# Reordering of the opening phase: memory-norm statistics, value scaling and key scaling moved behind the x scaling, splitting and first products

A Trainium2 kernel in Tile, reviewed for correctness before it was run.

## The reference

~~~python
import jax, jax.numpy as jnp
from jax import lax
import numpy as np
D_MODEL = 2048
BATCH = 1
SEQ = 512
DEPTH = 1
DEC_BATCH = 1
DEC_SEQ = 32
PAST_LEN = 128
CHUNK = 64
MEM_LEN = 256
RET_HEADS = 8
RET_HEAD_DIM = 128
RET_WIDTH = RET_HEADS * RET_HEAD_DIM
GMLP_GROUPS = 4
GMLP_GROUP_DIM = 128
GMLP_WIDTH = GMLP_GROUPS * GMLP_GROUP_DIM
GMLP_CHUNK = 128
XA_HEADS = 4
XA_HEAD_DIM = 128
XA_WIDTH = XA_HEADS * XA_HEAD_DIM
MIX_WIDTH = RET_WIDTH + GMLP_WIDTH + XA_WIDTH
IN_WIDTH = 4 * RET_WIDTH + 3 * GMLP_WIDTH + 2 * XA_WIDTH
ROPE_BASE = 10000.0
EPS = 1e-6
kernel_name = "hybrid_retention_gmlp_memxattn_stream_step"
def rmsnorm(x, g):
    x32 = x.astype(jnp.float32)
    y = x32 * lax.rsqrt(jnp.mean(x32 * x32, axis=-1, keepdims=True) + EPS)
    return (y * g.astype(jnp.float32)).astype(x.dtype)
def layernorm(x, g):
    x32 = x.astype(jnp.float32)
    mu = jnp.mean(x32, axis=-1, keepdims=True)
    var = jnp.mean(jnp.square(x32 - mu), axis=-1, keepdims=True)
    return ((x32 - mu) * lax.rsqrt(var + EPS) * g.astype(jnp.float32)).astype(x.dtype)
def rope(x, pos):
    dh = x.shape[-1]
    inv_freq = ROPE_BASE ** (-jnp.arange(0, dh, 2, dtype=jnp.float32) / dh)
    ang = pos.astype(jnp.float32)[:, None] * inv_freq[None, :]
    cos = jnp.cos(ang)[None, :, None, :]
    sin = jnp.sin(ang)[None, :, None, :]
    x32 = x.astype(jnp.float32)
    x1, x2 = x32[..., : dh // 2], x32[..., dh // 2:]
    return jnp.concatenate([x1 * cos - x2 * sin, x1 * sin + x2 * cos], axis=-1)
def retention_block(q, k, v, S0, log_gamma):
    L = q.shape[1]
    idx = jnp.arange(L, dtype=jnp.float32)
    diff = idx[:, None] - idx[None, :]
    causal = diff >= 0
    decay = jnp.where(causal[None], jnp.exp(log_gamma[:, None, None] * jnp.where(causal, diff, 0.0)[None]), 0.0)
    scores = jnp.einsum('bihd,bjhd->bhij', q, k) * decay[None]
    o_intra = jnp.einsum('bhij,bjhe->bihe', scores, v)
    q_decay = jnp.exp(log_gamma[None, :] * (idx[:, None] + 1.0))
    o_cross = jnp.einsum('bihd,bhde->bihe', q, S0) * q_decay[None, :, :, None]
    k_decay = jnp.exp(log_gamma[None, :] * (L - 1.0 - idx[:, None]))
    S_new = jnp.exp(log_gamma * L)[None, :, None, None] * S0 + jnp.einsum(
        'bjhd,bjhe->bhde', k * k_decay[None, :, :, None], v)
    return o_intra + o_cross, S_new
def retention_forward(q, k, v, S0, log_gamma):
    B, L, H, Dh = q.shape
    blk = CHUNK if L % CHUNK == 0 else L
    n = L // blk
    def to_blocks(t):
        return jnp.moveaxis(t.reshape(B, n, blk, H, t.shape[-1]), 1, 0)
    def step(S, qkv):
        qb, kb, vb = qkv
        o, S_next = retention_block(qb, kb, vb, S, log_gamma)
        return S_next, o
    S_final, o = lax.scan(step, S0.astype(jnp.float32), (to_blocks(q), to_blocks(k), to_blocks(v)))
    o = jnp.moveaxis(o, 0, 1).reshape(B, L, H, v.shape[-1])
    return o, S_final
def head_groupnorm(o, g):
    mu = jnp.mean(o, axis=-1, keepdims=True)
    var = jnp.mean(jnp.square(o - mu), axis=-1, keepdims=True)
    B, L, H, D = o.shape
    return ((o - mu) * lax.rsqrt(var + EPS)).reshape(B, L, H * D) * g.astype(jnp.float32)
def memory_kv(mem, g_mem, w_mem_kv):
    B, M, _ = mem.shape
    kv = rmsnorm(mem, g_mem) @ w_mem_kv
    mk, mv = jnp.split(kv, 2, axis=-1)
    return mk.reshape(B, M, XA_HEADS, XA_HEAD_DIM), mv.reshape(B, M, XA_HEADS, XA_HEAD_DIM)
def hybrid_layer(x, pos, S0, mem_k, mem_v, g_norm, w_in, g_ret, g_gmlp, w_s, b_s, w_out):
    B, L, _ = x.shape
    h = rmsnorm(x, g_norm)
    proj = h @ w_in
    cuts = [RET_WIDTH, 2 * RET_WIDTH, 3 * RET_WIDTH, 4 * RET_WIDTH,
            4 * RET_WIDTH + GMLP_WIDTH, 4 * RET_WIDTH + 2 * GMLP_WIDTH, 4 * RET_WIDTH + 3 * GMLP_WIDTH,
            4 * RET_WIDTH + 3 * GMLP_WIDTH + XA_WIDTH]
    rq, rk, rv, rg, gu, gv, gg, aq, ag = jnp.split(proj, cuts, axis=-1)
    rq = rope(rq.reshape(B, L, RET_HEADS, RET_HEAD_DIM), pos)
    rk = rope(rk.reshape(B, L, RET_HEADS, RET_HEAD_DIM), pos) * (RET_HEAD_DIM ** -0.5)
    rv = rv.reshape(B, L, RET_HEADS, RET_HEAD_DIM).astype(jnp.float32)
    log_gamma = jnp.log(1.0 - 2.0 ** (-5.0 - jnp.arange(RET_HEADS, dtype=jnp.float32)))
    ro, S_new = retention_forward(rq, rk, rv, S0, log_gamma)
    ro = head_groupnorm(ro, g_ret).astype(x.dtype) * jax.nn.silu(rg)
    gv_n = layernorm(gv, g_gmlp)
    blk = GMLP_CHUNK if L % GMLP_CHUNK == 0 else L
    n = L // blk
    vb = gv_n.reshape(B, n, blk, GMLP_GROUPS, GMLP_GROUP_DIM)
    w_mask = jnp.tril(w_s[:, :blk, :blk])
    s = jnp.einsum('gij,bnjgc->bnigc', w_mask, vb) + b_s[:, :blk].T[None, None, :, :, None]
    go = gu * s.reshape(B, L, GMLP_WIDTH) * jax.nn.silu(gg)
    aq = aq.reshape(B, L, XA_HEADS, XA_HEAD_DIM).astype(jnp.float32)
    sc = jnp.einsum('blhd,bmhd->bhlm', aq, mem_k.astype(jnp.float32)) * (XA_HEAD_DIM ** -0.5)
    p = jax.nn.softmax(sc, axis=-1)
    ao = jnp.einsum('bhlm,bmhd->blhd', p, mem_v.astype(jnp.float32)).reshape(B, L, XA_WIDTH)
    ao = ao.astype(x.dtype) * jax.nn.silu(ag)
    out = x + jnp.concatenate([ro, go, ao], axis=-1) @ w_out
    return out, S_new, gv_n
def setup_inputs(seed: int = 0) -> dict:
    key = jax.random.key(seed)
    ks = jax.random.split(key, 20)
    f32 = jnp.float32
    nrm = lambda k, shape, scale: jax.random.normal(k, shape, f32) * scale
    return {
        "x_prompt": nrm(ks[0], (BATCH, SEQ, D_MODEL), 1.0),
        "x_sample": nrm(ks[1], (DEC_BATCH, DEC_SEQ, D_MODEL), 1.0),
        "mem_prompt": nrm(ks[2], (BATCH, MEM_LEN, D_MODEL), 1.0),
        "state_ret": nrm(ks[3], (DEPTH, DEC_BATCH, RET_HEADS, RET_HEAD_DIM, RET_HEAD_DIM), 0.5),
        "cache_mem_k": nrm(ks[4], (DEPTH, DEC_BATCH, MEM_LEN, XA_HEADS, XA_HEAD_DIM), 1.0),
        "cache_mem_v": nrm(ks[5], (DEPTH, DEC_BATCH, MEM_LEN, XA_HEADS, XA_HEAD_DIM), 1.0),
        "g_norm": 1.0 + nrm(ks[6], (DEPTH, D_MODEL), 0.02),
        "w_in": nrm(ks[7], (DEPTH, D_MODEL, IN_WIDTH), D_MODEL ** -0.5),
        "g_ret": 1.0 + nrm(ks[8], (DEPTH, RET_WIDTH), 0.02),
        "g_gmlp": 1.0 + nrm(ks[9], (DEPTH, GMLP_WIDTH), 0.02),
        "w_s": nrm(ks[10], (DEPTH, GMLP_GROUPS, GMLP_CHUNK, GMLP_CHUNK), GMLP_CHUNK ** -0.5),
        "b_s": 1.0 + nrm(ks[11], (DEPTH, GMLP_GROUPS, GMLP_CHUNK), 0.02),
        "g_mem": 1.0 + nrm(ks[12], (DEPTH, D_MODEL), 0.02),
        "w_mem_kv": nrm(ks[13], (DEPTH, D_MODEL, 2 * XA_WIDTH), D_MODEL ** -0.5),
        "w_out": nrm(ks[14], (DEPTH, MIX_WIDTH, D_MODEL), MIX_WIDTH ** -0.5),
        "g_final": 1.0 + nrm(ks[15], (D_MODEL,), 0.02),
    }
def reference(x_prompt, x_sample, mem_prompt, state_ret, cache_mem_k, cache_mem_v,
              g_norm, w_in, g_ret, g_gmlp, w_s, b_s, g_mem, w_mem_kv, w_out, g_final):
    b_p, l_p, _ = x_prompt.shape
    l_s = x_sample.shape[1]
    pos_p = jnp.arange(l_p, dtype=jnp.int32)
    pos_s = PAST_LEN + jnp.arange(l_s, dtype=jnp.int32)
    hp, hs = x_prompt, x_sample
    sp_list, mk_list, mv_list, ss_list, vs_list = [], [], [], [], []
    for l in range(DEPTH):
        mk, mv = memory_kv(mem_prompt, g_mem[l], w_mem_kv[l])
        S0p = jnp.zeros((b_p, RET_HEADS, RET_HEAD_DIM, RET_HEAD_DIM), jnp.float32)
        hp, Sp, _ = hybrid_layer(hp, pos_p, S0p, mk, mv, g_norm[l], w_in[l], g_ret[l],
                                 g_gmlp[l], w_s[l], b_s[l], w_out[l])
        hs, Ss, vs = hybrid_layer(hs, pos_s, state_ret[l], cache_mem_k[l], cache_mem_v[l],
                                  g_norm[l], w_in[l], g_ret[l], g_gmlp[l], w_s[l], b_s[l], w_out[l])
        sp_list.append(Sp)
        mk_list.append(mk)
        mv_list.append(mv)
        ss_list.append(Ss)
        vs_list.append(vs)
    y_prompt = rmsnorm(hp, g_final)
    y_sample = rmsnorm(hs, g_final)
    return (y_prompt, y_sample, jnp.stack(sp_list), jnp.stack(mk_list), jnp.stack(mv_list),
            jnp.stack(ss_list), jnp.stack(vs_list))
_first_inputs = setup_inputs
def setup_inputs(seed=0):
    import zlib
    import numpy as np
    out = dict(_first_inputs(seed))
    spreads = {}
    factors = {}
    for name, (base, spread) in spreads.items():
        noise = np.random.default_rng([zlib.crc32(name.encode()), seed]).standard_normal(out[name].shape)
        drawn = base * np.exp(spread * noise) if base else spread * noise
        out[name] = __import__('jax').numpy.asarray(drawn.astype(out[name].dtype))
    for name, factor in factors.items():
        out[name] = (out[name] * factor).astype(out[name].dtype)
    return out
_narrow_inputs = setup_inputs
def setup_inputs(seed=0):
    out = dict(_narrow_inputs(seed))
    wider = {'g_ret': 9.13, 'g_gmlp': 3.22, 'b_s': 11.68, 'g_mem': 3.26, 'g_final': 3.09}
    for name, times in wider.items():
        mean = out[name].mean()
        out[name] = (mean + times * (out[name] - mean)).astype(out[name].dtype)
    return out
_drawn_inputs = setup_inputs
def setup_inputs(seed=0):
    import zlib
    import numpy as np
    out = dict(_drawn_inputs(seed))
    spreads = {}
    factors = {}
    for name, (base, spread) in spreads.items():
        noise = np.random.default_rng([zlib.crc32(name.encode()), seed]).standard_normal(out[name].shape)
        drawn = base * np.exp(spread * noise) if base else spread * noise
        out[name] = __import__('jax').numpy.asarray(drawn.astype(out[name].dtype))
    for name, factor in factors.items():
        out[name] = (out[name] * factor).astype(out[name].dtype)
    return out
~~~

## The kernel before

This version passed the check below.

Parts that the change does not touch are left out, as marked.

~~~python
from contextlib import ExitStack
from itertools import chain, zip_longest
import concourse.bass as bass
import concourse.tile as tile
from concourse import mybir
from concourse._compat import with_exitstack
F32 = mybir.dt.float32
F32R = mybir.dt.float32r
AF = mybir.ActivationFunctionType
ALU = mybir.AluOpType
AX = mybir.AxisListType
P = 128
D = 2048
KT = 16
TP = 512
TS = 32
T = TP + TS
TH = T // 2
RH = 8
GG = 4
XH = 4
MEM = 256
EPS = 1e-6
DH = 128
KS = 8
GAMMA = [1.0 - 2.0 ** (-5.0 - h) for h in range(RH)]
C_RQ, C_RK, C_RV, C_RG = 0, 1024, 2048, 3072
C_GU, C_GV, C_GG, C_AQ, C_AG = 4096, 4608, 5120, 5632, 6144
PAIRS = ([(f"xa{h}", C_AQ + h * P, C_AG + h * P) for h in range(XH)]
# ... lines 30 to 32 left out
NO = 8
CAT = (["xa0", "xa1", "xa2", "xa3", "r4", "r5", "g0", "g2"] + ["r0", "r1", "r2", "r3", "r6", "r7", "g1", "g3"])
ORDER = [n for n, _, _ in PAIRS] + [f"o{i}" for i in range(NO)]
K_ID, K_TRI, K_KA, K_KD, K_KS, K_QD, K_QD2, K_COS, K_SIN, K_ALL = (
    0, 128, 256, 264, 272, 280, 288, 296, 840, 1384)
G_MEM, G_NORM, G_RET, G_FIN, G_ALL = 0, KT, 2 * KT, 2 * KT + RH, 3 * KT + RH
# ... lines 39 to 62 left out
def step_kernel(ctx: ExitStack, tc: tile.TileContext, a, o):
    nc = tc.nc
    fixed = [True]
    def put(instruction):
        if fixed[0]:
            tc.keep_in_program_order(instruction)
    def copy(out, in_, scale=1.0):
        put(nc.scalar.activation(out=out, in_=in_, func=AF.Copy, scale=scale))
    def tt(out, in0, in1, op):
# ... lines 72 to 76 left out
    const = ctx.enter_context(tc.tile_pool(name="const", bufs=1))
    wp = ctx.enter_context(tc.tile_pool(name="wp", bufs=3))
    ap = ctx.enter_context(tc.tile_pool(name="ap", bufs=1))
    dp = ctx.enter_context(tc.tile_pool(name="dp", bufs=1, space=bass.MemoryType.DRAM))
    pmm = ctx.enter_context(tc.tile_pool(name="pmm", bufs=2, space=bass.MemoryType.PSUM))
    psm = ctx.enter_context(tc.tile_pool(name="psm", bufs=2, space=bass.MemoryType.PSUM))
    ct = const.tile([P, K_COS], F32, name="ct")
    gall = const.tile([P, G_ALL], F32, name="gall")
    gm, gn = gall[:, G_MEM:G_MEM + KT], gall[:, G_NORM:G_NORM + KT]
    gret, gfin = gall[:, G_RET:G_RET + RH], gall[:, G_FIN:G_FIN + KT]
    mhalf = const.tile([P, 8], F32, name="mhalf")
    ones = const.tile([P, P], F32, name="ones")
    ident = ct[:, K_ID:K_ID + P]
    tri = ct[:, K_TRI:K_TRI + P]
    cat = [dp.tile([P, 2, KS, TH], F32, name=f"cat{i}") for i in range(2)]
    cats = {b: dp.tile([P, KS, TH], F32, name=f"cat{b}") for b in ("S1", "S2", "S3", "S4")}
# ... lines 93 to 97 left out
    def acc(tag, name):
        return pmm.tile([P, 512], F32, tag=tag, name=name)
    def small(name):
        return psm.tile([P, 1024], F32, tag="sm", name=name)
# ... lines 102 to 110 left out
    A = {}
    def new_block(b, name):
        at = "S3" if b == "21" else b
        if b == "S4":
            t = ap.tile([P, 2, KS, TH], F32R, tag="S4", name=f"{name}S4")
            A[b] = [t[:, 0], t[:, 1]]
        else:
            A[b] = [ap.tile([P, KS, TH], F32R, tag=f"{at}{u}", name=f"{name}{b}{u}") for u in "hl"]
        return A[b]
    def raw_weight(name):
        return wp.tile([P, KS, 2, P], F32, tag="raw", name=name, bufs=3)
    def unit(name, shape=None):
        shape = shape or [P, KS, P]
        return (wp.tile(shape, F32R, tag="whi", name=f"h_{name}", bufs=3), wp.tile(shape, F32R, tag="wlo", name=f"l_{name}", bufs=3))
    W = {}
    def load_half(i, half):
        if i < len(ORDER):
            w = W.setdefault(ORDER[i], {})
            if half not in w:
                if i + half == 0:
                    w[half] = ap.tile([P, KS, 2, P], F32, tag="S3h", name="wxa0_0")
# ... lines 132 to 134 left out
    def sources(name, key):
        w = W[name]
        r1, r2 = w[0], w[1]
        if key == "t2":
            tt(r1[:, :, 0, :], r1[:, :, 1, :], r1[:, :, 0, :], ALU.subtract)
            w["T2"] = wp.tile([P, KS, P], F32, tag="tmp", name=f"{name}T2", bufs=1)
# ... lines 141 to 145 left out
        if key == "t3":
            tt(r1[:, :, 1, :], r2[:, :, 1, :], r1[:, :, 1, :], ALU.subtract)
            return r1[:, :, 1, :]
        return {"11": r1[:, :, 0, :], "12": r1[:, :, 1, :], "21": r2[:, :, 0, :], "22": r2[:, :, 1, :],
                "t4": r2[:, :, 0, :]}[key]
    SEVEN = ("11", "21", "t2", "t1", "t3", "22", "t4")
    FOUR = {"xa0": (), "o0": ("11", "12", "21", "22"),
# ... lines 153 to 155 left out
    def begin():
        if len(begun) < len(units):
# ... lines 158 to 161 left out
            u = unit(f"{name}{key}")
            copy(u[0], src)
            begun.append((src, u))
    def ahead():
        if done[0] < len(units):
            if done[0] == len(begun):
                begin()
            name, key = units[done[0]]
            src, u = begun[done[0]]
            tt(u[1], src, u[0].bitcast(F32), ALU.subtract)
            W[name][key] = u
            done[0] += 1
            begin()
    def multiply(ps, w, x, start, middle=None):
        for k in range(KS):
            if middle and k == 3:
                middle()
            for j, (ww, xx) in enumerate(((w[0], x[0]), (w[0], x[1]), (w[1], x[0]))):
                matmul(ps[:, 0:TH], lhsT=ww[:, k, :], rhs=xx[:, k, :], start=start and k == 0 and j == 0,
                                 stop=k == KS - 1 and j == 2, skip_group_check=True)
    def product(ps, name, key, b, start, middle=None):
        ahead()
        multiply(ps, W[name][key], A[b], start, middle)
    def part(name):
        return wp.tile([P, TH], F32, tag="part", name=name, bufs=3)
    def project(name, make, other=iter(()), drain=True):
        i = ORDER.index(name)
        load_half(i + 1, 0)
        x0 = make(f"{name}_0")
        y, x = acc("Y", f"{name}y"), acc("X", f"{name}x")
        product(y, name, "11", "11", True)
        u1 = part(f"{name}u1")
        copy(u1, y[:, 0:TH])
        next(other, None)
        product(x, name, "21", "12", True)
        tt(x0[:, 0:TH], u1, x[:, 0:TH], ALU.add)
        next(other, None)
        product(y, name, "t2", "S2", False)
        u2 = part(f"{name}u2")
        copy(u2, y[:, 0:TH])
        next(other, None)
        z = acc("X", f"{name}z")
        product(z, name, "t1", "S1", True)
        p5 = part(f"{name}p5")
        copy(p5, z[:, 0:TH])
        next(other, None)
        product(y, name, "t3", "S3", False)
        x1 = make(f"{name}_1")
        tt(x1[:, TH:T], p5, y[:, 0:TH], ALU.add)
        load_half(i + 1, 1)
        next(other, None)
        product(z, name, "22", "S4", False)
        tt(x1[:, 0:TH], u2, z[:, 0:TH], ALU.add)
        next(other, None)
        product(y, name, "t4", "22", False)
        copy(x0[:, TH:T], y[:, 0:TH])
        if drain:
            for _ in other:
# ... lines 220 to 224 left out
    def silu2(x, th):
        put(nc.scalar.activation(out=th, in_=x, func=AF.Tanh, scale=0.5))
        stt(x, th, 1.0, x, ALU.add, ALU.mult)
    def token_sums(ps, at, x, tiles, start, stop):
        for i, (t0, t1) in enumerate(tiles):
            matmul(ps[0:t1 - t0, at + i:at + i + 1], lhsT=x[:, t0:t1], rhs=ones[:, 0:1], start=start and i == 0, stop=stop,
                             skip_group_check=True)
    def token_factors(sums, name):
        n, m = sums.shape
        r = const.tile([P, 8], F32, tag="factors", name=name, bufs=2)
        put(nc.vector.tensor_scalar(out=r[0:n, 0:m], in0=sums, scalar1=1.0 / D, scalar2=EPS, op0=ALU.mult, op1=ALU.add))
        rsqrt(r[0:n, 0:m], r[0:n, 0:m], n)
        return r
    def diagonals(r, n, m, pool, name):
        d = pool.tile([n, m, n], F32, name=name)
        tt(d, ident[0:n, 0:n].unsqueeze(1).to_broadcast([n, m, n]), r[0:n, 0:m].unsqueeze(2).to_broadcast([n, m, n]),
           ALU.mult)
        return d
    def to_all_partitions(ps, d):
        n, m, _ = d.shape
        for i in range(0, m, 4):
            k = min(4, m - i)
            matmul(ps[:, i * n:(i + k) * n], lhsT=ones[0:n, :], rhs=d[0:n, i:i + k].rearrange("p i t -> p (i t)"),
                   start=True, stop=True)
    nc.scalar.dma_start(out=gall, in_=a["gains"])
    nc.vector.memset(mhalf, -0.5)
    nc.vector.memset(ones, 1.0)
    warm = small("warm")
    for _ in range(11):
        matmul(warm[:, 0:P], lhsT=ones, rhs=ones, start=True, stop=True)
    def plain(name, end, between):
        ps = {}
        for j, (k, c, g) in enumerate(((0, 0, 0), (0, 1, 0), (0, 1, 1), (0, 0, 1), (1, 0, 0), (1, 1, 0), (1, 1, 1), (1, 0, 1))):
            if j % 2 == 0:
                ahead()
            if k == 0:
                ps[c, g] = acc("YX"[j % 2], f"{name}p{j}")
# ... lines 262 to 265 left out
    with tc.tile_pool(name="mkv", bufs=1, reuse_waits="tile") as mkv, ExitStack() as ctx_x:
        mkT_p = mkv.tile([P, XH, MEM], F32, name="mkT_p")
        mv_p = mkv.tile([P, 2, 512], F32, name="mv_p")
        pb = ctx_x.enter_context(tc.tile_pool(name="pb", bufs=1, reuse_waits="tile"))
        with tc.tile_pool(name="pa", bufs=1, reuse_waits="tile") as pa:
            mem = [ap.tile([P, KS, MEM], F32, tag=f"12{u}", name=f"mem{u}") for u in "hl"]
            mm = [[ap.tile([P, KS, MEM], F32R, tag=f"S{2 - i}{u}", name=f"mm{i}{u}") for u in "hl"] for i in range(2)]
            rm_bc = pa.tile([P, MEM], F32, name="rm_bc")
            r_bc = pa.tile([P, T], F32, name="r_bc")
            xk = [ap.tile([P, 2, KS, TH], F32, tag="S4", name="x0"), pb.tile([P, 2, KS, TH], F32, name="x1")]
            ssx = pa.tile([P, 6], F32, name="ssx")
            def load_mem(k0, k1):
                nc.sync.dma_start(out=mem[k0 // KS][:, k0 % KS:k0 % KS + k1 - k0], in_=a["mem"][:, k0:k1])
            def load_x(k0, k1):
                nc.sync.dma_start(out=xk[k0 // KS][:, :, k0 % KS:k0 % KS + k1 - k0], in_=a["xH"][:, :, k0:k1])
            def load_kv(which, q, pieces=1, tag=None):
                if tag:
                    r = ap.tile([P, 4, 512], F32, tag=tag, name=f"{which}{q}")
                else:
                    r = wp.tile([P, 4, 512], F32, tag="raw", name=f"{which}{q}", bufs=3)
                n = 4 // pieces
                for u in range(0, 4, n):
                    if which == "wk" and q == 0:
                        load_mem(u, u + n)
                    nc.sync.dma_start(out=r[:, u:u + n].rearrange("p k c -> p (k c)"),
                                      in_=a[which][q, :, u * 512:(u + n) * 512])
                return r
            def unit_kv(name, src):
                u = unit(name, [P, 2, 512])
                split(u[0], u[1], src)
                return u
            def halve(x, k):
                while k > 1:
                    k //= 2
# ... lines 300 to 302 left out
            def load_tokens(t):
                n = tokens(t)
                if t < 4:
                    xt[t] = ap.tile([P, D], F32, tag=("S3h", "S3l", "11h", "11l")[t], name=f"xt{t}")
                    nc.sync.dma_start(out=xt[t], in_=a["x"][t * P:t * P + n])
                else:
                    xt[t] = (wp.tile([TS, D // 2], F32, tag="tmp", name="xt4a", bufs=1),
                             const.tile([TS, D // 2], F32, tag="cs", name="xt4b"))
                    for i, x in enumerate(xt[t]):
                        nc.sync.dma_start(out=x, in_=a["x"][t * P:t * P + n, i * D // 2:(i + 1) * D // 2])
            def square_x(t):
                if t < 4:
                    put(nc.scalar.activation(out=xt[t], in_=xt[t], func=AF.Square, accum_out=ssx[:, t:t + 1]))
                else:
                    for i, x in enumerate(xt[t]):
                        put(nc.scalar.activation(out=x, in_=x, func=AF.Square, accum_out=ssx[0:TS, t + i:t + i + 1]))
                    tt(ssx[0:TS, t:t + 1], ssx[0:TS, t:t + 1], ssx[0:TS, t + 1:t + 2], ALU.add)
            def block(b, src):
                hi, lo = new_block(b, "A")
                for k in range(0, KS, 4):
                    u = slice(k, k + 4)
                    split(hi[:, u], lo[:, u], src[:, u])
            mem_tiles = token_tiles(0, MEM)
            wk = [load_kv("wk", 0, 2)]
            load_mem(4, 8)
# ... lines 328 to 334 left out
            wv = [load_kv("wv", 0, 1, "22l")]
            nc.sync.dma_start(out=ct, in_=a["table"][:, 0:K_COS])
            load_tokens(4)
            load_tokens(2)
# ... lines 339 to 350 left out
            def square_mem(u, n):
                i, ks = u // 4, slice(u % 4 * 2, u % 4 * 2 + 2 * n)
                put(nc.scalar.activation(out=mem[i][:, ks], in_=mem[i][:, ks], func=AF.Square))
            def key_unit(u):
                i, k0 = u // 4, u % 4 * 2
                if u < 8:
                    w, src = unit(f"k{u}", [P, 2, 512]), wk[u // 2][:, u % 2 * 2:u % 2 * 2 + 2]
                    if u:
                        copy(w[0], src)
                    for k in (k0, k0 + 1):
                        copy(mm[i][0][:, k], mem[i][:, k], scale=gm[:, KS * i + k:KS * i + k + 1])
                    if not u:
                        copy(w[0], src)
                    tt(w[1], src, w[0].bitcast(F32), ALU.subtract)
                    for k in (k0, k0 + 1):
                        stt(mm[i][1][:, k], mem[i][:, k], gm[:, KS * i + k:KS * i + k + 1], mm[i][0][:, k].bitcast(F32),
                            ALU.mult, ALU.subtract)
                    ku[u] = w
                if u in (2, 4):
                    square_mem(u - 2, 2)
            vu = {}
            def value_unit(v):
                if v < 8:
                    vu[v] = unit_kv(f"v{v}", wv[v // 2][:, v % 2 * 2:v % 2 * 2 + 2])
            kps = [acc(tag, f"k{h}") for h, tag in enumerate("YXYX")]
            key_unit(0)
            for u in range(8):
                key_unit(u + 1)
                if u == 4:
                    part0 = halve(mem[0], KS)
                elif u == 6:
                    square_x(0)
                    value_unit(0)
                    square_x(1)
                elif u == 7:
                    value_unit(1)
                    square_x(4)
                for k in range(2 * u, 2 * u + 2):
                    for h in range(XH):
                        for j, (wi, mi) in enumerate(((0, 0), (1, 0), (0, 1))):
                            matmul(kps[h][:, 0:MEM], lhsT=ku[u][wi][:, k - 2 * u, h * P:(h + 1) * P],
                                   rhs=mm[k // KS][mi][:, k % KS], start=k + j == 0, stop=k == KT - 1 and j == 2)
            vps = small("vps")
            def value(v, part=None):
                for k in range(2 * v, 2 * v + 2) if part is None else (2 * v + part,):
                    for m in range(2):
                        for j, (mi, wi) in enumerate(((0, 0), (0, 1), (1, 0))):
                            matmul(vps[:, m * 512:(m + 1) * 512],
                                   lhsT=mm[k // KS][mi][:, k % KS, m * P:(m + 1) * P], rhs=vu[v][wi][:, k - 2 * v],
                                   start=(k == 0 and j == 0), stop=(k == KT - 1 and j == 2))
            def scale_x(i, k0, k1):
                for k in range(k0, k1):
                    stt(xk[i][:, :, k], xk[i][:, :, k], gn[:, KS * i + k:KS * i + k + 1], halves(r_bc), ALU.mult, ALU.mult)
            def split_x(i, k0, k1):
                if k0 == 0:
                    new_block(f"1{i + 1}", "A")
                h = A[f"1{i + 1}"]
                split(h[0][:, k0:k1], h[1][:, k0:k1], xk[i][:, 0, k0:k1])
            value_unit(2)
            value(0)
            square_x(2)
            value_unit(3)
            value(1)
            square_x(3)
            value_unit(4)
            r = token_factors(ssx[:, 0:5], "r")
            value(2)
            square_mem(4, 2)
            d = diagonals(r, P, 5, pa, "r_d")
            value_unit(5)
            value(3)
            value(4, 0)
            ps = small("r_ps")
            to_all_partitions(ps, d)
            copy(r_bc, ps[:, 0:T])
            value(4, 1)
            square_mem(6, 2)
            scale_x(0, 0, 4)
            value_unit(6)
            for h in range(XH):
                copy(mkT_p[:, h], kps[h][:, 0:MEM])
            value(5)
            scale_x(0, 4, 8)
            value_unit(7)
            part1 = halve(mem[1], KS)
            value(6)
            ps = small("rm_ps")
            token_sums(ps, 512, part0, mem_tiles, True, False)
            token_sums(ps, 512, part1, mem_tiles, False, True)
            rm = token_factors(ps[:, 512:514], "rm")
            split_x(0, 0, 4)
            split_x(0, 4, 8)
            value(7)
            d = diagonals(rm, P, 2, pa, "rm_d")
            for m in range(2):
                copy(mv_p[:, m], vps[:, m * 512:(m + 1) * 512], scale=rm[:, m:m + 1])
            first = const.tile([P, 2, T], F32, tag="cs", name="Xxa0")
            pair = first[:, 0, :], first[:, 1, :]
            (h11, h21), (h12, h22) = ((x[:, 0], x[:, 1]) for x in xk)
            fps = {}
            def first_products(i, c, g):
                if i == 0:
                    fps[c, g] = acc("YX"[c], f"xa0p{c}{g}")
                for k in range(KS):
                    matmul(fps[c, g][:, 0:TH], lhsT=W["xa0"][i][:, k, c, :], rhs=xk[i][:, g, k],
                           start=i + k == 0, stop=i * k == KS - 1)
                if i:
                    copy(pair[c][:, g * TH:(g + 1) * TH], fps[c, g][:, 0:TH])
            load_half(1, 0)
            load_half(1, 1)
            first_products(0, 0, 1)
            to_all_partitions(ps, d)
            copy(rm_bc, ps[:, 0:MEM])
            scale_x(1, 0, 4)
            first_products(0, 1, 1)
            scale_x(1, 4, 8)
            for h in range(XH):
                tt(mkT_p[:, h], mkT_p[:, h], rm_bc, ALU.mult)
            ahead()
            first_products(0, 0, 0)
            nc.sync.dma_start(out=o["cache_k"], in_=mkT_p)
            split_x(1, 0, 4)
            split_x(1, 4, 8)
            first_products(0, 1, 0)
            tt(h11, h11, h21, ALU.subtract)
            tt(h21, h21, h22, ALU.add)
            block("22", h22)
            first_products(1, 0, 1)
            first_products(1, 1, 1)
            tt(h22, h22, h11, ALU.subtract)
            block("S2", h22)
            ahead()
            first_products(1, 0, 0)
            block("S1", h21)
            nc.sync.dma_start(out=o["cache_v"].rearrange("(m p) c -> p m c", p=P), in_=mv_p)
            first_products(1, 1, 0)
            def last_sums():
                block("S3", h11)
                yield
                tt(h12, h12, h22, ALU.subtract)
                yield
                block("S4", h12)
                put(nc.vector.tensor_scalar(out=gret, in0=gret, scalar1=0.5, scalar2=None, op0=ALU.mult))
                yield
            sums_left = last_sums()
        with tc.tile_pool(name="px", bufs=1, reuse_waits="tile") as px:
            def attend(h, aq, sg):
                hs = slice(h * P, (h + 1) * P)
                mkT_s = px.tile([P, MEM], F32, tag="mk", name=f"mk{h}")
                nc.sync.dma_start(out=mkT_s, in_=a["ck"][:, h])
                silu2(sg, px.tile([P, T], F32, tag="th", name=f"xth{h}"))
                yield
                pr = px.tile([P, 5, MEM], F32, tag="pr", name=f"pr{h}")
                st = px.tile([P, 3, 5], F32, tag="st", name=f"st{h}", bufs=2)
                for (t0, t1) in ((0, 4), (4, 5)):
                    n = tokens(t0)
                    ps = small(f"sc{h}_{t0}")
                    for t in range(t0, t1):
                        matmul(ps[0:n, (t - t0) * MEM:(t - t0 + 1) * MEM],
                                         lhsT=aq[:, t * P:t * P + n], rhs=mkT_p[:, h] if t < 4 else mkT_s, start=True, stop=True)
                    put(nc.vector.tensor_reduce(
                        out=st[0:n, 0, t0:t1],
                        in_=ps[0:n, 0:(t1 - t0) * MEM].rearrange("p (t m) -> p t m", m=MEM),
                        axis=AX.X, op=ALU.max, negate=True))
                    put(nc.vector.tensor_scalar(out=st[0:n, 0, t0:t1], in0=st[0:n, 0, t0:t1], scalar1=DH ** -0.5,
                                            scalar2=None, op0=ALU.mult))
                    for t in range(t0, t1):
                        put(nc.scalar.activation(out=pr[0:n, t, :], in_=ps[0:n, (t - t0) * MEM:(t - t0 + 1) * MEM],
                                             func=AF.Exp, bias=st[0:n, 0, t:t + 1], scale=DH ** -0.5,
                                             accum_out=st[0:n, 1, t:t + 1]))
                    put(nc.vector.reciprocal(out=st[0:n, 2, t0:t1], in_=st[0:n, 1, t0:t1]))
                    put(nc.vector.tensor_scalar(out=st[0:n, 2, t0:t1], in0=st[0:n, 2, t0:t1], scalar1=0.5, scalar2=None,
                                                op0=ALU.mult))
                    for t in range(t0, t1):
                        copy(pr[0:n, t, :], pr[0:n, t, :], scale=st[0:n, 2, t:t + 1])
                yield
                yield
                mv_s = px.tile([P, 2, P], F32, tag="mk", name=f"mv{h}")
                nc.sync.dma_start(out=mv_s, in_=a["cv"][:, :, hs])
                pT = []
                for m in range(2):
                    ps = small(f"pT_ps{h}_{m}")
                    for t in range(5):
                        n = tokens(t)
                        put(nc.tensor.transpose(ps[:, t * P:t * P + n], pr[0:n, t, m * P:(m + 1) * P], ident[0:n, 0:n]))
                    pT.append(px.tile([P, T], F32, tag=("pT", "th")[m], name=f"pT{h}{m}"))
                    copy(pT[m], ps[:, 0:T])
                yield
                ps = small(f"ao{h}")
                for m in range(2):
                    matmul(ps[:, 0:TP], lhsT=mv_p[:, m, hs], rhs=pT[m][:, 0:TP], start=(m == 0), stop=(m == 1))
                for m in range(2):
                    matmul(ps[:, TP:T], lhsT=mv_s[:, m], rhs=pT[m][:, TP:T], start=(m == 0), stop=(m == 1))
                tt(sg, ps[:, 0:T], sg, ALU.mult)
                keep(f"xa{h}", sg)
            other = sums_left
            for h in range(XH):
                other = chain(other, attend(h, *pair))
                if h + 1 < XH:
                    pair = project(f"xa{h + 1}", lambda name: px.tile([P, T], F32, tag="X", name=f"X{name}", bufs=3), other, False)
                    fixed[0] = False
            for _ in other:
                pass
    with tc.tile_pool(name="pr", bufs=1, reuse_waits="tile") as pr_:
        stats = [pr_.tile([P, 5, 8], F32, name=f"stats{i}") for i in range(2)]
        for s_ in stats:
            nc.vector.memset(s_, 1.0)
        def tmp(name):
            return pr_.tile([P, 5, P], F32, tag="tmp", name=name, bufs=3)
        def flat(t):
            return t.rearrange("p t e -> p (t e)")[:, 0:T]
        cs = const.tile([P, 2, T], F32, tag="cs", name="cs")
        nc.scalar.dma_start(out=cs, in_=a["table"][:, K_COS:].rearrange("p (u t) -> p u t", u=2))
        cos, sin = cs[:, 0, :], cs[:, 1, :]
        def rope(x, name):
            sw = flat(tmp(f"sw_{name}"))
            copy(sw[0:64], x[64:128])
            copy(sw[64:128], x[0:64])
            tt(x, x, cos, ALU.mult)
            tt(sw, sw, sin, ALU.mult)
            tt(x, x, sw, ALU.add)
        first_k = pr_.tile([P, 5, P], F32, tag="kn", name="kN0")
        first_v = pr_.tile([P, 5, P], F32, tag="v", name="vN0", bufs=2)
        kept = {}
        def scores(h, q, k):
# ... lines 576 to 578 left out
            for _ in range(3):
                yield
            ps = small(f"s{h}")
            for t in range(5):
                n = tokens(t)
                nc.tensor.matmul(ps[0:n, t * P:t * P + n], lhsT=k[:, t * P:t * P + n], rhs=q[:, t * P:t * P + n],
                                 start=True, stop=True)
            sT = flat(tmp(f"sT{h}"))
            stt(sT[:, 0:TP].rearrange("p (t i) -> p t i", t=4), ps[:, 0:TP].rearrange("p (t i) -> p t i", t=4),
                ct[:, K_KA + h:K_KA + h + 1], tri.unsqueeze(1).to_broadcast([P, 4, P]), ALU.mult, ALU.mult)
            stt(sT[0:TS, TP:T], ps[0:TS, TP:T], ct[0:TS, K_KA + h:K_KA + h + 1], tri[0:TS, 0:TS], ALU.mult, ALU.mult)
            yield
            pk = small(f"pk{h}")
            for t in range(5):
                n = tokens(t)
                nc.tensor.transpose(pk[0:n, t * P:(t + 1) * P], k[:, t * P:t * P + n], ident)
            kN = pr_.tile([P, 5, P], F32, tag="kn", name=f"kN{h}") if h else first_k
            copy(kN[:, 0:4, :], pk[:, 0:512].rearrange("p (t e) -> p t e", t=4), scale=ct[:, K_KD + h:K_KD + h + 1])
            copy(kN[0:TS, 4, :], pk[0:TS, 512:640], scale=ct[0:TS, K_KS + h:K_KS + h + 1])
            kept[h] = (q, sT, kN)
        def retain(h, x, sg):
# ... lines 600 to 602 left out
            yield
            pv = small(f"pv{h}")
            for t in range(5):
                n = tokens(t)
                nc.tensor.transpose(pv[0:n, t * P:(t + 1) * P], x[:, t * P:t * P + n], ident)
            v = pr_.tile([P, 5, P], F32, tag="v", name=f"vN{h}", bufs=2) if h else first_v
            copy(v[:, 0:4, :], pv[:, 0:512].rearrange("p (t e) -> p t e", t=4))
            copy(v[0:TS, 4, :], pv[0:TS, 512:640])
            yield
            pu = small(f"pu{h}")
            for t in range(5):
                n = tokens(t)
                nc.tensor.matmul(pu[:, t * P:(t + 1) * P], lhsT=kN[0:n, t, :], rhs=v[0:n, t, :], start=True, stop=True)
            S = pr_.tile([P, 6, P], F32, tag="S", name=f"S{h}")
            nc.sync.dma_start(out=S[:, 4, :], in_=a["state_ret"][h])
            copy(S[:, 0, :], pu[:, 0:P])
            for t in range(1, 4):
                stt(S[:, t, :], S[:, t - 1, :], gam ** P, pu[:, t * P:(t + 1) * P], ALU.mult, ALU.add)
            stt(S[:, 5, :], S[:, 4, :], gam ** TS, pu[:, 512:640], ALU.mult, ALU.add)
            nc.sync.dma_start(out=o["state_p"][h], in_=S[:, 3, :])
            nc.sync.dma_start(out=o["state_s"][h], in_=S[:, 5, :])
            yield
            yield
            po = small(f"po{h}")
            for t in range(5):
                n = tokens(t)
                nc.tensor.matmul(po[0:n, t * P:(t + 1) * P], lhsT=sT[0:n, t * P:t * P + n], rhs=v[0:n, t, :],
                                 start=True, stop=(t == 0))
                if t > 0:
                    nc.tensor.matmul(po[0:n, t * P:(t + 1) * P], lhsT=q[:, t * P:t * P + n],
                                     rhs=S[:, t - 1 if t < 4 else 4, :], start=False, stop=True)
            s_ = stats[h % 2]
            bn = pr_.tile([P, 5, 6], F32, tag="bn", name=f"bn{h}", bufs=2)
# ... lines 636 to 639 left out
            nc.vector.tensor_scalar(out=s_[:, :, 2], in0=s_[:, :, 1], scalar1=ct[:, K_QD2 + h:K_QD2 + h + 1],
                                    scalar2=EPS, op0=ALU.mult, op1=ALU.add)
            rsqrt(s_[:, :, 3], s_[:, :, 2], P)
            yield
            nc.vector.tensor_scalar(out=s_[:, :, 4], in0=s_[:, :, 3], scalar1=ct[:, K_QD + h:K_QD + h + 1],
                                    scalar2=None, op0=ALU.mult)
            on = tmp(f"on{h}")
            for t in range(5):
                n = tokens(t)
                nc.vector.tensor_scalar(out=on[0:n, t, :], in0=po[0:n, t * P:(t + 1) * P], scalar1=s_[0:n, t, 0:1],
                                        scalar2=s_[0:n, t, 4:5], op0=ALU.subtract, op1=ALU.mult)
            yield
            pt = small(f"pt{h}")
            for t in range(5):
                n = tokens(t)
                nc.tensor.transpose(pt[:, t * P:t * P + n], on[0:n, t, :], ident[0:n, 0:n])
            stt(sg, pt[:, 0:T], gret[:, h:h + 1], sg, ALU.mult, ALU.mult)
            keep(f"r{h}", sg)
        def make_vg(name):
            return pr_.tile([P, T], F32, tag="vg", name=f"X{name}", bufs=3)
        other = iter(())
        for h in range(RH):
            q, k = project(f"qk{h}", lambda name: pr_.tile([P, T], F32, tag="qk", name=f"X{name}", bufs=4), other, False)
            x, sg = project(f"vg{h}", make_vg, chain(other, scores(h, q, k)))
            other = retain(h, x, sg)
        gv0 = const.tile([P, 2, T], F32, tag="cs", name="Xgv0")
        gvT = list(project("gv0", lambda name: gv0[:, int(name[-1]), :], other, False))
    with tc.tile_pool(name="pg", bufs=1, reuse_waits="tile") as pg:
        gg_bc = pg.tile([P, 512], F32, name="gg_bc")
        bs_bc = pg.tile([P, 512], F32, name="bs_bc")
        wsT = pg.tile([P, GG, P], F32, name="wsT")
        nc.sync.dma_start(out=wsT, in_=a["wsT"])
        nc.scalar.dma_start(out=gg_bc, in_=a["g_gmlp"].to_broadcast([P, 512]))
        nc.scalar.dma_start(out=bs_bc, in_=a["b_s"].to_broadcast([P, 512]))
        def make(name):
            return pg.tile([P, T], F32, tag="X", name=f"X{name}", bufs=5)
        def cat_sums(k):
            c = pg.tile([P, 2, 2, TH], F32, tag="c", name=f"cats{k}", bufs=2)
            for i in range(2):
                nc.sync.dma_start(out=c[:, i], in_=cat[i][:, :, k])
            b11, b21, b12, b22 = (c[:, i, g] for i in range(2) for g in range(2))
            sums(b11, b21, b12, b22, (b22, b11, b21, b12))
            for b, x in zip(("S1", "S2", "S3", "S4"), (b22, b11, b21, b12)):
                nc.sync.dma_start(out=cats[b][:, k], in_=x)
        def sums(b11, b21, b12, b22, out):
            s1, s2, s3, s4 = out
            tt(s1, b21, b22, ALU.add)
            tt(s3, b11, b21, ALU.subtract)
            tt(s2, s1, b11, ALU.subtract)
            tt(s4, b12, s2, ALU.subtract)
        def in_turn(*steps):
            for step in steps:
# ... lines 692 to 695 left out
        gvN = pg.tile([P, 5, 512], F32, name="gvN")
        tt(wsT, wsT, tri.unsqueeze(1).to_broadcast([P, GG, P]), ALU.mult)
        def rows_of_v():
            stats = {}
            for t in range(6):
                if t < 5:
                    n = tokens(t)
                    pv = small(f"gv{t}")
                    for g in range(GG):
                        nc.tensor.transpose(pv[0:n, g * P:(g + 1) * P], gvT[g][:, t * P:t * P + n], ident)
                    bn = pg.tile([P, 12], F32, tag="bn", name=f"gbn{t}", bufs=2)
# ... lines 707 to 711 left out
                if t > 0:
                    (pv, bn), n = stats.pop(t - 1), tokens(t - 1)
                    stt(bn[0:n, 10:11], bn[0:n, 6:7], -1.0, bn[0:n, 9:10], ALU.mult, ALU.mult)
                    nc.scalar.activation(out=gvN[0:n, t - 1, :], in_=pv[0:n, 0:512], func=AF.Identity,
                                         bias=bn[0:n, 10:11], scale=bn[0:n, 9:10])
                    tt(gvN[0:n, t - 1, :], gvN[0:n, t - 1, :], gg_bc[0:n], ALU.mult)
                yield
            nc.sync.dma_start(out=o["state_v"], in_=gvN[0:TS, 4, :])
        K7 = KS - 1
        def load_block(b):
            hi, lo = new_block(b, "C")
            src = cats[b] if b in cats else cat[int(b[1]) - 1][:, int(b[0]) - 1]
            nc.sync.dma_start(out=lo[:, 0:K7].bitcast(F32), in_=src[:, 0:K7])
        def split_block(b):
            hi, lo = A[b]
# ... lines 727 to 737 left out
        def gate_steps(g, gu, gate):
            silu2(gate, pg.tile([P, T], F32, tag="th", name=f"gth{g}"))
            sp = small(f"sp{g}")
            for t in range(5):
                n = tokens(t)
                nc.tensor.matmul(sp[:, t * P:t * P + n], lhsT=gvN[0:n, t, g * P:(g + 1) * P], rhs=wsT[0:n, g, 0:n],
                                 start=True, stop=True)
            yield
            s = pg.tile([P, T], F32, tag="s", name=f"s{g}")
# ... lines 747 to 749 left out
            tt(s[:, TP:T], sp[:, TP:T], b[:, 0:TS], ALU.add)
            stt(gu, gu, 0.5, s, ALU.mult, ALU.mult)
            tt(gate, gu, gate, ALU.mult)
            gates[g] = gate
            if g < 2:
# ... lines 755 to 770 left out
        zfirst = const.tile([P, 2, 2, TH], F32, tag="cs", name="z0")
        x7 = {f"{g + 1}{i + 1}": gates[2 + i][:, g * TH:(g + 1) * TH] for i in range(2) for g in range(2)}
        nc.sync.dma_start(out=zfirst, in_=a["xH"][:, :, 0:2])
        s7 = pg.tile([P, 4, TH], F32, tag="c", name="s7", bufs=2)
# ... lines 775 to 802 left out
        z0 = dp.tile([P, 2, 2, TH], F32, name="z0d")
        nc.sync.dma_start(out=z0, in_=zfirst)
    with tc.tile_pool(name="po", bufs=1, reuse_waits="tile") as po_:
        zT = po_.tile([P, 2, KT, TH], F32, name="zT")
        ss = const.tile([P, 2, T], F32, tag="cs", name="ss")
# ... lines 808 to 818 left out
        TQ = TH // 4
# ... lines 820 to 835 left out
        def last_square(c, g):
            s = po_.tile([P, T], F32, tag="last", name=f"last{c}{g}", bufs=1)
# ... lines 838 to 905 left out
_OUTS = [("y", (P, 2, KT, TH)), ("state_p", (RH, P, P)), ("cache_k", (P, XH, MEM)), ("cache_v", (MEM, 512)),
# ... lines 907 to 933 left out
def kernel(**inputs):
# ... lines 935 to 939 left out
    for name, v in laid_out({k: np.asarray(v) for k, v in inputs.items()}).items():
        arrays[f"in_{name}"] = v
        a[name] = nc.dram_tensor(f"in_{name}", v.shape, mybir.dt.from_np(v.dtype), kind="ExternalInput").ap()
    for name, shape in _OUTS:
        o[name] = nc.dram_tensor(f"out_{name}", shape, F32, kind="ExternalOutput").ap()
# ... lines 945 to 953 left out
~~~

## The change

The change brings the x path forward. The second half of x is scaled and split, and block "22" is built, while the first `xa0` products run on the TensorEngine. The memory norm (`part1`, `rm`, `rm_d`, `rm_bc`) and the scaling of `mv_p` and `mkT_p` are needed only for the cache outputs and attention, so they move into later gaps between products. The arithmetic is unchanged; only the issue order differs.

~~~diff
--- before.py
+++ after.py
@@ -429,22 +429,14 @@
             value_unit(6)
             for h in range(XH):
                 copy(mkT_p[:, h], kps[h][:, 0:MEM])
             value(5)
+            value_unit(7)
             scale_x(0, 4, 8)
-            value_unit(7)
-            part1 = halve(mem[1], KS)
             value(6)
-            ps = small("rm_ps")
-            token_sums(ps, 512, part0, mem_tiles, True, False)
-            token_sums(ps, 512, part1, mem_tiles, False, True)
-            rm = token_factors(ps[:, 512:514], "rm")
             split_x(0, 0, 4)
             split_x(0, 4, 8)
             value(7)
-            d = diagonals(rm, P, 2, pa, "rm_d")
-            for m in range(2):
-                copy(mv_p[:, m], vps[:, m * 512:(m + 1) * 512], scale=rm[:, m:m + 1])
             first = const.tile([P, 2, T], F32, tag="cs", name="Xxa0")
             pair = first[:, 0, :], first[:, 1, :]
             (h11, h21), (h12, h22) = ((x[:, 0], x[:, 1]) for x in xk)
             fps = {}
@@ -458,31 +450,39 @@
                     copy(pair[c][:, g * TH:(g + 1) * TH], fps[c, g][:, 0:TH])
             load_half(1, 0)
             load_half(1, 1)
             first_products(0, 0, 1)
+            scale_x(1, 0, 4)
+            scale_x(1, 4, 8)
+            first_products(0, 1, 1)
+            split_x(1, 0, 4)
+            split_x(1, 4, 8)
+            block("22", h22)
+            first_products(0, 0, 0)
+            ahead()
+            part1 = halve(mem[1], KS)
+            first_products(0, 1, 0)
+            tt(h11, h11, h21, ALU.subtract)
+            ps = small("rm_ps")
+            token_sums(ps, 512, part0, mem_tiles, True, False)
+            token_sums(ps, 512, part1, mem_tiles, False, True)
+            rm = token_factors(ps[:, 512:514], "rm")
+            tt(h21, h21, h22, ALU.add)
+            d = diagonals(rm, P, 2, pa, "rm_d")
+            first_products(1, 0, 1)
+            for m in range(2):
+                copy(mv_p[:, m], vps[:, m * 512:(m + 1) * 512], scale=rm[:, m:m + 1])
+            first_products(1, 1, 1)
             to_all_partitions(ps, d)
             copy(rm_bc, ps[:, 0:MEM])
-            scale_x(1, 0, 4)
-            first_products(0, 1, 1)
-            scale_x(1, 4, 8)
-            for h in range(XH):
-                tt(mkT_p[:, h], mkT_p[:, h], rm_bc, ALU.mult)
-            ahead()
-            first_products(0, 0, 0)
-            nc.sync.dma_start(out=o["cache_k"], in_=mkT_p)
-            split_x(1, 0, 4)
-            split_x(1, 4, 8)
-            first_products(0, 1, 0)
-            tt(h11, h11, h21, ALU.subtract)
-            tt(h21, h21, h22, ALU.add)
-            block("22", h22)
-            first_products(1, 0, 1)
-            first_products(1, 1, 1)
             tt(h22, h22, h11, ALU.subtract)
             block("S2", h22)
             ahead()
             first_products(1, 0, 0)
             block("S1", h21)
+            for h in range(XH):
+                tt(mkT_p[:, h], mkT_p[:, h], rm_bc, ALU.mult)
+            nc.sync.dma_start(out=o["cache_k"], in_=mkT_p)
             nc.sync.dma_start(out=o["cache_v"].rearrange("(m p) c -> p m c", p=P), in_=mv_p)
             first_products(1, 1, 0)
             def last_sums():
                 block("S3", h11)
~~~

## The check

The check is the build for the chip, then a run in the instruction-level simulator with its race detector on. The run must end, and the outputs must be finite and agree with the reference within bounds. The ways it can end:

A. it passes
B. a data race: two accesses to the same memory (SBUF, PSUM or DRAM) that nothing orders, a PSUM bank conflict among them
C. a semaphore race: a wait that different increments can meet, or an increment or clear that is not ordered with a wait and can change what the wait sees
D. deadlock or hang: instructions wait on each other for ever, whether the build finds the cycle, the simulator stops, or the run times out
E. NaN or inf turns up in an output or on the way
F. wrong values: finite, but they differ from the reference by more than the check allows
G. a read of memory that was never written or still holds another tile's data, or an access out of bounds
H. the build refuses the kernel: no space, an operand or instruction that the hardware rules do not allow, or a check of the builder such as low-precision accumulation
I. the chip stops the program with an error

## The review, before the run

**Slots 12h and 12l: the place of least trust.** `mem` is allocated as `ap.tile([P, KS, MEM], F32, tag=f"12{u}", ...)`, so `mem[0]` holds 12h and `mem[1]` holds 12l. Pool `ap` has `bufs=1`. `split_x(1, 0, 4)` calls `new_block("12", "A")`, which makes two tiles of the same tags. The first write to each new tile must wait until the old one is released, and that release depends on every access to the old tile.

Before the change, every access to `mem` came earlier. `part1 = halve(mem[1], KS)` and both `token_sums` calls preceded `split_x(1, ...)`. Now the order is `split_x(1, 0, 4)`, `split_x(1, 4, 8)`, `block("22", h22)`, `first_products(0, 0, 0)`, `ahead()`, `halve(mem[1], KS)`, `first_products(0, 1, 0)`, then the sums. So `mem` is still in use after its successors' first writes.

Engine by engine:
- ScalarE: the high copy into new 12h waits for `mem[0]`. Its last reader is `token_sums(ps, 512, part0, ...)`, because `part0` is evidently a view of `mem[0]` left by an in-place halving. The TensorEngine can reach that matmul: the intervening `first_products(0, ...)` read only `xk[0]` and `W["xa0"][0]`. This wait alone costs time but can end.
- VectorE: the low subtraction is the first write to new 12l and waits for `mem[1]`. That release needs the halving adds (8 to 4 to 2 to 1) and then `token_sums` of `part1`. The adds come later on VectorE.
- `fixed[0]` is still True here; it becomes False only after the first `project`. `put` therefore calls `tc.keep_in_program_order`, and the adds cannot overtake the subtraction.

The cycle is: low subtraction → release of `mem[1]` → halving adds → low subtraction. A second buffer is not available under `bufs=1`. The build should report a slot deadlock. Stale reads or wrong sums would require the slot to change hands early, which the release rule prevents.

The bodies of `halve`, `split` and `tt` are partly omitted. An escape would need `halve` to run off VectorE, to copy out of `mem` earlier, or to be free to move. Its call site comes after the split in any case, and nothing visible suggests another engine.

**Checked and safe:**
- x values: all four `first_products(0, ...)` and `split_x(0, ...)` precede `tt(h11, h11, h21, ...)` and `tt(h21, h21, h22, ...)`. The `(1, *, 1)` products and `block("22", h22)` precede the rewrite of `h22`. After `scale_x(1, ...)`, `h12` is not rewritten until `last_sums`.
- PSUM accumulators: Y and X have two buffers each. `kps` is evacuated to `mkT_p` before the four `fps` tiles need them.
- PSUM "sm": there are two slots. `vps` lives longer, but `r_ps` is already copied to `r_bc`, so `rm_ps` fits. No third tile is requested before `mv_p` is copied.
- `rm_ps`: sums use columns 512 to 513 and the broadcast uses 0 to 255, in different banks; `token_factors` reads the sums first.
- `mm` in S1 and S2: `value(7)`, its last use, precedes `block("S2", ...)` and `block("S1", ...)`.
- `value_unit(7)` moved up: `whi`/`wlo` have three buffers, and v4 is finished by `value(4, 1)`.
- `mkT_p` is scaled by `rm_bc` before the `cache_k` DMA, and `mv_p` before the `cache_v` DMA; `attend` comes later.
- Shapes, dtypes and numerics are unchanged.

Chances: A 7%, B 1%, C 1%, D 86%, E 0.5%, F 1%, G 2%, H 1%, I 0.5%.

Forecast: D.

## The result

The version deadlocked.

~~~text
DeadlockException: Deadlock detected!
Tile wxa2_0_746 (needed by I-747, InstDMACopy from kernel.py::134) is waiting for a slot of tag 'raw' of pool 'wp' (bufs=3); all of that tag's slots are held by wxa0_1_159, wxa1_0_594, wxa1_1_596.
Tile A12l_625 (needed by I-627, InstTensorTensor from kernel.py::72) is waiting for a slot of tag '12l' of pool 'ap' (bufs=1); all of that tag's slots are held by meml_109.
If the tiles on a line above must be live at the same time, raise bufs= for their tag or give some of them another tag.
  line 945, in kernel: with tile.TileContext(nc) as tc:
~~~

## The repair

A later version passed the same check. Against the failing version:

~~~diff
--- before.py
+++ after.py
@@ -289,22 +289,24 @@
                         load_mem(u, u + n)
                     nc.sync.dma_start(out=r[:, u:u + n].rearrange("p k c -> p (k c)"),
                                       in_=a[which][q, :, u * 512:(u + n) * 512])
                 return r
             def unit_kv(name, src):
                 u = unit(name, [P, 2, 512])
                 split(u[0], u[1], src)
                 return u
             def halve(x, k):
-                while k > 1:
+                while k > 2:
                     k //= 2
                     tt(x[:, 0:k], x[:, 0:k], x[:, k:2 * k], ALU.add)
-                return x[:, 0]
+                s = part("sqm")[:, 0:MEM]
+                tt(s, x[:, 0], x[:, 1], ALU.add)
+                return s
             xt = {}
             def load_tokens(t):
                 n = tokens(t)
                 if t < 4:
                     xt[t] = ap.tile([P, D], F32, tag=("S3h", "S3l", "11h", "11l")[t], name=f"xt{t}")
                     nc.sync.dma_start(out=xt[t], in_=a["x"][t * P:t * P + n])
                 else:
                     xt[t] = (wp.tile([TS, D // 2], F32, tag="tmp", name="xt4a", bufs=1),
                              const.tile([TS, D // 2], F32, tag="cs", name="xt4b"))
@@ -448,24 +450,24 @@
                            start=i + k == 0, stop=i * k == KS - 1)
                 if i:
                     copy(pair[c][:, g * TH:(g + 1) * TH], fps[c, g][:, 0:TH])
             load_half(1, 0)
             load_half(1, 1)
             first_products(0, 0, 1)
             scale_x(1, 0, 4)
             scale_x(1, 4, 8)
             first_products(0, 1, 1)
+            block("22", h22)
+            part1 = halve(mem[1], KS)
+            first_products(0, 0, 0)
             split_x(1, 0, 4)
             split_x(1, 4, 8)
-            block("22", h22)
-            first_products(0, 0, 0)
             ahead()
-            part1 = halve(mem[1], KS)
             first_products(0, 1, 0)
             tt(h11, h11, h21, ALU.subtract)
             ps = small("rm_ps")
             token_sums(ps, 512, part0, mem_tiles, True, False)
             token_sums(ps, 512, part1, mem_tiles, False, True)
             rm = token_factors(ps[:, 512:514], "rm")
             tt(h21, h21, h22, ALU.add)
             d = diagonals(rm, P, 2, pa, "rm_d")
             first_products(1, 0, 1)
~~~

## Which parts matter

Each of these was run through the same check:

- only the part of the repair at lines 298 to 301 (from `while k > 1:`) of the failing version: deadlocked ("DeadlockException: Deadlock detected! / Tile A12l_626 (needed by I-628, InstTensorTensor from kernel.py::72) is waiting for a slot of tag '12l' of pool 'ap' (bufs=1); all of that tag's slots are held by meml_109. / Tile wxa2_0_748 (needed by I-749, InstDMACopy from kernel.py::134) is waiting for a slot of tag 'raw' of pool 'wp' (bufs=3); all of that tag's slots are held by wxa0_1_159, wxa1_0_595, wxa1_1_597.")
- only the part of the repair at lines 457 to 462 (from `split_x(1, 0, 4)`) of the failing version: passed the check

## Why

**The fault.** `mem` is allocated from pool `ap` (`bufs=1`) under tags `12h` and `12l`. `split_x(1, 0, 4)` calls `new_block("12", "A")`, whose two tiles use the same two tags. `A12l` can therefore be written only after the last access to `meml`, that is `mem[1]`.

**Code order in the failing version.**
1. `meml` is written by `load_mem`, then squared in place.
2. `split_x(1, 0, 4)` makes the first write to `A12l`, a low-part subtraction made by `tt`. This is the waiter.
3. `part1 = halve(mem[1], KS)` comes later and adds in place: 8 planes to 4, to 2, to 1. The removed line `return x[:, 0]` shows that `part1` is a view of `meml`.
4. `token_sums(ps, 512, part1, ...)` reads that view and is the last use of the holder.

So the waiter stands in front of the holder's remaining uses. The subtraction needs `meml` released, and the release needs the halving adds. Those adds are also `tt` calls behind the subtraction, and `fixed[0]` is still True, so `put` keeps program order. The body of `tt` is left out, but the message names an `InstTensorTensor` from `kernel.py::72`, the first line of that body. The cycle closes: "Tile A12l_625 ... is waiting for a slot of tag '12l' of pool 'ap' (bufs=1)", held by `meml_109`.

`A12h` is absent from the message. `mem[0]` was halved much earlier, at `u == 4`. Its last reader, `token_sums` of `part0`, is a matmul behind products that need only `xk[0]` and `W["xa0"][0]`. That wait can end.

**The other line of the message.** `wxa2_0` is first written in code after all of this, by `load_half(i + 1, 0)` inside `project("xa1", ...)`. Its holders come earlier in code. `wxa0_1` is read by the `first_products(1, ...)` calls, which follow the blocked `token_sums` of `part1`. The `wxa1` halves still have readers in the stalled stretch and in the `project` call itself. The move-only run passes without touching tag `raw`, so this line is a consequence and not a second cause.

**The repair.** The runs of parts decide.
- Moving the block alone passes. The halving adds now precede `split_x(1, ...)`, so no add waits behind the subtraction. `token_sums` of `part1` still follows the split in code. It is a matmul, though, and the TensorEngine reaches it without any `A12` tile, so the remaining wait ends. This cures the cycle.
- Changing `halve` alone deadlocks with the same two tags and holders. The result goes into a `part("sqm")` tile, which frees `meml` from `token_sums`, but the adds that read `meml` still stand behind the split. This edit is not needed to pass. With the move it lets `mem` be released after the last add instead of after the matmuls, so it can shorten a wait. No timing is shown.

Inside the moved lines, the position of `halve` before `split_x(1, ...)` is what breaks the cycle. `block("22", h22)` uses tags `22h` and `22l`, and `first_products(0, 0, 0)` reads only `xk[0]` and a weight, so moving them looks incidental. Moving `halve` alone was not run. Raising `bufs` for tag `12l`, as the message suggests, was not run either, and whether space allows it is not shown.

## On a chip

The build stops, so no program reaches a chip and no chip run is shown. An order like this would hang if it were issued: the skill page "TensorE: Matmul & The Clock Gate" gives the VectorEngine queue as strict FIFO, and "Debugging Trainium Hangs" lists unsatisfiable waits as a cause of hangs. By the code, dropping the wait instead would overwrite the squares in `mem[1]` before they were summed.

## The review in hindsight

The review named the fault and the letter. The deciding step was to notice that `mem` and `new_block("12", "A")` share tags with `bufs=1`, and then to list the remaining accesses to `mem` after the new position of the split.

It also separated the two halves correctly. For 12h it said "This wait alone costs time but can end", which fits the absence of `A12h` from the message. For 12l it gave the cycle through the halving adds, and it used `fixed[0]` to rule out their overtaking the subtraction. The move-only run bears this out, since a wait on the later matmul turned out harmless.

It took `part0` to be a view of `mem[0]` from a partly omitted body and said so; the repair's removed line `return x[:, 0]` confirms it. It did not mention tag `raw`, but that line of the message is only a consequence, so nothing was lost.

## What to carry to other kernels

When work is moved later, list every tile it still reads or writes, and look for a tile of the same tag whose first write now comes earlier in the code. With `bufs=1`, a remaining use on the engine that makes that first write, with program order kept, closes a cycle. For a remaining use on another engine, check whether that engine, or anything the use depends on, also waits behind that first write; if so the cycle closes there too, and if not that wait can end. When a deadlock message lists several tiles, look first for one all of whose holders are used again behind the waiter; the others may only be stalled behind it.
